# A change to a kernel

A Trainium2 kernel in raw Bass. Each change is traced through the code before it is run; then its result is given, and at the end why.

## The inputs

From the reference program:

~~~python
D_MODEL = 2048
BATCH = 1
SEQ = 256
DEPTH = 1
N_DIFF_HEADS = 8
DIFF_QK_DIM = 64
DIFF_V_DIM = 2 * DIFF_QK_DIM
N_DSA_HEADS = 8
DSA_HEAD_DIM = 128
N_IDX_HEADS = 16
IDX_DIM = 64
INDEX_TOPK = 256
D_FF = ((8 * D_MODEL // 3 + 255) // 256) * 256
ROPE_THETA = 500000.0
ROPE_FRACTION = 4
Q_BLOCK = 128
ADA_CHUNKS = 6
RMS_EPS = 1e-6
DIFF_Q = N_DIFF_HEADS * 2 * DIFF_QK_DIM
DIFF_K = N_DIFF_HEADS * 2 * DIFF_QK_DIM
DIFF_V = N_DIFF_HEADS * DIFF_V_DIM
DSA_Q = N_DSA_HEADS * DSA_HEAD_DIM
DSA_K = DSA_HEAD_DIM
DSA_V = DSA_HEAD_DIM
IDX_Q = N_IDX_HEADS * IDX_DIM
IDX_K = IDX_DIM
IDX_W = N_IDX_HEADS
PROJ_SIZES = (DIFF_Q, DIFF_K, DIFF_V, DSA_Q, DSA_K, DSA_V, IDX_Q, IDX_K, IDX_W)
PROJ_TOTAL = sum(PROJ_SIZES)
MIX_WIDTH = DIFF_V + N_DSA_HEADS * DSA_HEAD_DIM
GRID_W = 64
N_META = 16
EPS = 1e-6
NEG_INF = -1e30
NA_HEADS = 8
NA_HEAD_DIM = 128
NA_WIN_ROWS = 8
NA_WIN_COLS = 16
NA_COL_BLOCK = 16
NA_KEY_COLS = NA_COL_BLOCK + NA_WIN_COLS
MLA_HEADS = 8
MLA_Q_RANK = 512
def setup_inputs(seed=0):
    out = dict(first_inputs(seed))
    for name, value in second_inputs(seed + 1).items():
        if name != "x":
            out[name + "_2"] = value
    return out
def setup_inputs(seed=0):
    import zlib
    import numpy as np
    out = dict(_drawn_inputs(seed))
    spreads = {}
    factors = {'g_ffn_post': 3.429,
     'lambda_q1': 8.0,
     'na_q_g_2': 3.783,
     'na_k_g_2': 3.006,
     'na_meta_bias_2': 11.905,
     'mla_cq_g_2': 4.405,
     'mla_q_g_2': 4.319,
     'mla_k_g_2': 4.763,
     'conv_b_2': 30.433,
     'na_rpb_2': 5.655,
     'na_out_g_2': 2.758,
     'mla_out_g_2': 2.79,
     'ffn_norm_g_2': 4.083}
    for name, (base, spread) in spreads.items():
        noise = np.random.default_rng([zlib.crc32(name.encode()), seed]).standard_normal(out[name].shape)
        drawn = base * np.exp(spread * noise) if base else spread * noise
        out[name] = __import__('jax').numpy.asarray(drawn.astype(out[name].dtype))
    for name, factor in factors.items():
        out[name] = (out[name] * factor).astype(out[name].dtype)
    return out
~~~

## The kernel

This version passes the check below. Parts that the changes do not touch are left out, as marked.

~~~python
from contextlib import ExitStack
import math
import numpy as np
import concourse.bass as bass
from concourse import mybir
from concourse.alu_op_type import AluOpType as ALU
F32 = mybir.dt.float32
F32R = mybir.dt.float32r
I32 = mybir.dt.int32
ACT = mybir.ActivationFunctionType
AX = mybir.AxisListType.X
P = 128
D = 2048
KT = D // P
S = 256
# ... lines 16 to 20 left out
COLS = 512
UK = 4
RAW = 4
SPLIT = 2
# ... lines 25 to 60 left out
def constants():
# ... lines 62 to 85 left out
    p = np.arange(P)
# ... lines 87 to 92 left out
    positions = np.concatenate([META + np.arange(S), [META - 1], np.arange(META - 1)]).astype(np.float32)
# ... lines 94 to 103 left out
FREED_NA = BLOCKS_NA - 11
FREED_OUT2 = BLOCKS_OUT2 - 11
FREED_ALL = BLOCKS_ALL - 22
# ... lines 107 to 112 stand in the diff
UNIT_OUT1 = UNIT_INDEX + 4 * (ADA_OUT1 - ADA_INDEX)
def in1_unit(part, n):
    return 19 * part + (n // 2 * 4 + (3 if n % 2 else 1) if n < 8 else 8 + n)
def in1_width(n):
    return PROJ1 - 10 * COLS if ORDER_IN1[n] == 10 else COLS
# ... lines 118 to 121 left out
def ada_unit_at(s, q):
    if s >= ADA_INDEX:
        return UNIT_INDEX + 4 * (s - ADA_INDEX) + q
    part, half = divmod(s - ADA_IN1, 2)
# ... lines 126 to 131 left out
class Count:
    def __init__(self, at=0):
        self.at, self.i, self.per = at, None, 0
# ... lines 135 to 138 left out
        self.at, self.i = self.start + self.per * times, None
    def value(self, more=0, every=1):
        n = (self.at + more) // every
        return n if self.i is None or not self.per else n + self.i * (self.per // every)
    def rounds(self):
        return self.value(RAW, RAW)
class Chain:
    def __init__(self, eng, sem):
        self.eng, self.sem, self.n = eng, sem, Count()
    def __call__(self, *links):
        for ins in links:
            ins.then_inc(self.sem, 1)
        self.n.at += len(links)
        self.eng.wait_ge(self.sem, self.n.value())
def program(nc, a):
    with ExitStack() as ctx:
# ... lines 155 to 157 left out
        def place(name, shape, dt=F32, at=None):
            size = 4 * int(np.prod(shape[1:]))
            if at is None:
                at, cursor[0] = cursor[0], (cursor[0] + size + 31) // 32 * 32
            return nc.alloc_sbuf_tensor_at(name, shape, dt, offset=at)
# ... lines 163 to 194 left out
        rstd = place("rstd", [P, 4])
# ... lines 196 to 218 left out
        (proj, rope1, posf, causal, vtok, score, relu, selbias, ikk, dout, sheets, turned), end = over(
# ... lines 220 to 222 left out
        assert end <= arena_end, end - arena_end
        vtok_at, sheets_at = arena + 4 * (43 * S + 6 * S + S + 3 * P), end - 12288
        assert vtok_at + 8 * D <= end - 12288 - 4 * 8 * S
# ... lines 226 to 228 left out
        rows_x = place("rows_x", [64, S], at=vtok_at + 4 * 2 * 9 * P)
        (rope_s, rope_c), _ = over(sheets_at, ("rope_s", [P, 2, 2, S]), ("rope_c", [P, 2, 2, S]))
# ... lines 231 to 236 stand in the diff
                                           ("branch_a_ssq", [P, 2, S]))
        branch_f_ssq = place("branch_f_ssq", [P, 2, S], at=x_lo_at + 4 * D)
        res2_ssq = place("res2_ssq", [P, 2, NC], at=arena)
        (proj2, vtok2, sheets2, turned2, na_out, mla_out), end = over(
            arena, ("proj2", [P, 43, N2]), ("vtok2", [P, 3, 8, P]), ("sheets2", [P, 3, 2, N2]),
            ("turned2", [P, 2, 3 * S]), ("na_out", [P, 8, NC]), ("mla_out", [P, 8, NC]))
        assert end <= arena_end, end - arena_end
        sq_wide = place("sq_wide", [P, 7, N2], at=end - 4 * 8 * NC)
        stat2 = place("stat2", [16, 2, N2], at=end - 4 * 2 * 8 * NC - 4 * 2 * 3 * S)
# ... lines 246 to 253 left out
        bank = [ctx.enter_context(nc.psum_tensor(f"bank{i}", [P, COLS], F32)) for i in range(8)]
# ... lines 255 to 262 left out
        tile_done = sem("tile_done")
        bank_freed = sem("bank_freed")
        up_freed = sem("up_freed")
        ada_cols = sem("ada_cols")
        ada_copied = sem("ada_copied")
# ... lines 268 to 281 left out
        n_sq, n_col, n_rstd, n_bc, n_app, n_hi, n_lo = (sem("norm_" + s) for s in (
            "squared", "summed", "rstd", "spread", "applied", "high", "low"))
        r_sin, r_cos, r_sum, r_out = sem("rope_sin"), sem("rope_cos"), sem("rope_summed"), sem("rope_copied")
# ... lines 285 to 310 left out
        norms, at = {}, dict(sq=0, col=0, presum=0, norm=0, group=0, use=0, split=0)
        def norm(name, n, dim, groups, uses, split=False, presum=None, given=None, shared=None, direct=0,
# ... lines 313 to 316 left out
            tiles = 0 if given is not None else sum(len(g) for g in groups) + (shared is not None)
# ... lines 318 to 324 left out
        def g_col(v, rows=P):
            return vec[0:rows, v:v + 1]
        def one(rows=P):
# ... lines 328 to 352 left out
        for part, first_tile in (("na_q0", 0), ("na_q1", 4), ("na_k0", 8), ("na_k1", 12)):
# ... lines 354 to 376 left out
            return bank[1 if g % 2 else 3] if g < 16 else bank[4 * (g % 2) + 3]
        def square_ring(name):
# ... lines 379 to 384 stand in the diff
            if name == "diff":
# ... lines 386 to 391 stand in the diff
            return n["first"][what] + {"norm": 1, "group": len(n["groups"]), "use": len(n["uses"]),
                                       "split": len(n["uses"]), "col": 1 if n["presum"] is not None else
                                       sum(len(g) for g in n["groups"]) + (n["shared"] is not None)}[what]
        def pair(k):
            return rope1[:, k, :].unsqueeze(1).broadcast_to([P, 2, S])
        RA, RB, RM = cst[:, C_RA:C_RA + P], cst[:, C_RB:C_RB + P], cst[0:64, C_RM:C_RM + 64]
        turns1 = [(rows_x[:, :], rope1[0:64, 5, :], rope1[0:64, 4, :], cst[0:64, C_RX:C_RX + 64], None, rows_x[:, :])]
        turns1 += [(x, pair(k + 1), pair(k), rot, None, x) for x, k, rot in (
# ... lines 400 to 403 left out
        def rope_buf(which, ring, src):
            if which == "one":
                b = (rope_s if ring == 0 else rope_c)
# ... lines 407 to 413 stand in the diff
            if buf is rope_s or buf is rope_c:
                v = buf[0:rows, r % 2, :, :]
                return v if len(src.shape) == 3 else buf[0:rows, r % 2, 0, :]
            return buf[0:rows, r % 2, 0:width]
        K16 = [(4 * q, 4) for q in range(4)]
        K_O = K16[2:] + K16[:2]
        K44 = [(4 * q, 4) for q in range(8)] + [(32 + 3 * q, 3) for q in range(4)]
        FOUR = [P] * 4
        TAIL1 = [P, P, PROJ1 - 42 * P]
# ... lines 423 to 431 left out
        def _(sp):
            u = Count()
            def load(src, nk, ncol):
# ... lines 435 to 437 left out
                if u.at >= RAW:
                    sp.wait_ge(raw_free[slot], u.value(0, RAW))
                dst = raw[slot][:, 0:nk * ncol].rearrange("p (k c) -> p k c", k=nk)
                sp.dma_start(dst, src).then_inc(raw_loaded[slot], 16)
# ... lines 442 to 504 left out
            sp.wait_ge(tile_done, 4 + 4 * (BLOCKS_OUT1 + 22 + 4))
# ... lines 506 to 528 left out
        def _(pool):
# ... lines 530 to 539 left out
            def presum(name, src):
                both, n = norms[name]["presum"], norms[name]["n"]
                pool.wait_ge(n_presum, added_up.value())
                chain(pool.tensor_tensor(both[:, 1, 0:n], src, src, ALU.mult))
                pool.tensor_tensor(both[:, 0, 0:n], both[:, 0, 0:n], both[:, 1, 0:n], ALU.add).then_inc(n_presum, 1)
                added_up.at += 1
            def presum_blocks(name, buf, freed):
                n = norms[name]["n"]
                with pool.Fori(0, 3) as i:
                    added_up.enter(i, 4)
                    chain.n.enter(i, 4)
                    for m in range(4):
                        pool.wait_ge(bank_freed, 4 + 4 * freed + i * 4 + m + 1)
# ... lines 553 to 587 left out
            def rotate_cos(which, after):
                steps, first = TURNS[which]
                after()
                for j, (src, _, cos, _, _, _) in enumerate(steps):
                    r = first + j
                    if r >= 2:
                        pool.wait_ge(r_out, r - 1)
                    pool.tensor_tensor(rope_at(rope_buf(which, 1, src), r, src), src, cos,
                                       ALU.mult).then_inc(r_cos, 1)
            def add_branch(name, branch, first):
                for t in range(KT):
# ... lines 599 to 601 left out
                    pool.tensor_tensor(x_res[:, t, 0:S], x_res[:, t, 0:S], branch[:, t, :],
                                       ALU.add).then_inc(added, 1)
            for r, (src, sin, cos, _, _, _) in enumerate(turns1):
                pool.wait_ge(rows_in[r], 16 * (2, 8, 8, 8, 4)[r])
                if r >= 2:
                    pool.wait_ge(r_sum, r - 1)
                    pool.wait_ge(r_out, r - 1)
# ... lines 609 to 624 left out
            pool.wait_ge(tile_done, 4 + 4 * BLOCKS_IN1 + 1)
# ... lines 626 to 629 left out
            pool.wait_ge(tile_done, 4 + 4 * (BLOCKS_OUT1 + 22))
# ... lines 631 to 633 left out
            pool.wait_ge(ada_copied, 24)
# ... lines 635 to 647 left out
            pool.wait_ge(tile_done, 4 + 4 * BLOCKS_IN2)
# ... lines 649 to 653 left out
            rotate_cos("query", lambda: pool.wait_ge(bank_freed, 4 + 4 * (FREED_IN2 + 4)))
            pool.wait_ge(tile_done, 4 + 4 * BLOCKS_UP)
            pool.wait_ge(n_col, norm_end("na_out", "col"))
            presum_heads("mla_out", mla_out, 24, 4)
            pool.wait_ge(r_sum, len(turns1) + 9)
# ... lines 659 to 661 left out
            pool.wait_ge(tile_done, 4 + 4 * BLOCKS_NA + 1)
# ... lines 663 to 666 left out
        def _(act):
            d, su, t, ad, ur = Count(), Count(), Count(4), Count(), Count()
            def split(width=UK * COLS, skip=0, used=0, tiles=None):
                ur.at += skip
                slot, ps = ur.at % RAW, d.at % SPLIT
                act.wait_ge(raw_loaded[slot], ur.rounds() * 16)
                if tiles is not None and d.at >= SPLIT - 1:
                    act.wait_ge(tile_done, t.value(tiles))
                elif used:
                    act.wait_ge(split_used, su.value(used))
                act.activation(w_hi[ps][:, 0:width], raw[slot][:, 0:width], ACT.Copy).then_inc(hi_ready, 1)
                d.at += 1
# ... lines 679 to 681 left out
            def split_block(units, skip=0, width=UK * COLS, behind=UK * COLS, before=None):
                for j in range(1, units + 1):
                    if before:
                        before(j)
# ... lines 686 to 694 stand in the diff
                with act.Fori(0, times) as i:
                    for c, per in zip(counts, pers):
# ... lines 697 to 700 left out
            def load_pack(j, done):
                for name, row, rows in PACKS[j]:
# ... lines 703 to 707 left out
                    src = a[name].rearrange("a b c -> a (b c)") if len(a[name].shape) == 3 else a[name]
# ... lines 709 to 717 left out
            act.dma_start(pos_i[:, :], a["positions"][0:1, :].broadcast_to([P, S])).then_inc(pos_in, 16)
            for j, name in enumerate(("lambda_q1", "lambda_k1", "lambda_q2", "lambda_k2")):
                act.dma_start(lam_in[:, j, :], a[name][0:1, :].broadcast_to([P, 64])).then_inc(lam_in_s, 16)
# ... lines 721 to 724 left out
            for g in range(KT // 2):
                act.wait_ge(x_turned, g + 1)
                act.activation(x_res[:, 2 * g:2 * g + 2, 0:S], bank[g % 2][:, :].rearrange(
                    "p (t n) -> p t n", t=2), ACT.Copy).then_inc(x_copied, 1)
            def take_row(s):
# ... lines 730 to 734 left out
                act.activation(ada_acc[:, :], bank[7][:, :], ACT.Copy).then_inc(ada_rows, 1)
            def take_columns(s):
                act.wait_ge(ada_cols, s + 1)
                act.activation(mod[:, 4 * ADA_ORDER[s]:4 * ADA_ORDER[s] + 4], bank[7][:, 0:4],
                               ACT.Copy).then_inc(ada_copied, 1)
            def take_ada(sums=bank[4][:, 0:4]):
                act.wait_ge(ada_cols, ad.value(1))
                act.activation(mod[:, bass.ds(ad.value() * 4, 4)], sums, ACT.Copy).then_inc(ada_copied, 1)
# ... lines 743 to 749 left out
            act.dma_start(mbias[:, :, 1:META + 1], src.unsqueeze(0).broadcast_to([P, 8, META])).then_inc(mb_in, 16)
# ... lines 751 to 753 left out
            def sines(first, tables):
                for j, dst in enumerate(tables):
                    act.wait_ge(angle_ready, first + j + 1)
                    act.activation(dst, dst, ACT.Sin).then_inc(rope_ready, 1)
            def square_into(name, j, src):
# ... lines 759 to 763 left out
                act.activation(ring[0:src.shape[0], j % slots, 0:n["n"]], src, ACT.Square).then_inc(n_sq, 1)
# ... lines 765 to 786 left out
            def gather(r, rows, tiles, dst):
                for j in range(4):
                    for g in range(32 // rows):
                        act.dma_start(dst[32 * j + rows * g:32 * j + rows * g + rows, :, :],
                                      proj[64 * g:64 * g + rows, tiles + j:tiles + 8:4, :]).then_inc(rows_in[r], 16)
            def scatter(r, rows, tiles, src, one=None):
                act.wait_ge(r_out, r + 1)
# ... lines 794 to 799 left out
            def rope_rows(n):
                done = {3: 2, 4: 3, 6: 5, 8: 7, 10: 9}
                if n in done:
                    act.wait_ge(bank_freed, 4 + 4 * (33 + done[n]))
# ... lines 804 to 811 left out
                elif n == 7:
                    act.wait_ge(r_out, 1)
# ... lines 814 to 817 left out
                elif n == 8:
                    gather(3, 16, T_DK, rows_d[:, 2:4, :])
                elif n == 9:
                    scatter(1, 16, T_IQ, rows_iq)
                elif n == 10:
                    scatter(2, 16, T_DQ, rows_d[:, 0:2, :])
                    gather(4, 32, T_SQ, rows_sq)
            for u in range(44):
# ... lines 826 to 828 left out
                if part < 3 and n >= 9:
                    highs("attn_pre", 4 * part + 4 + 2 * (n - 9), 4 * part + 6 + 2 * (n - 9))
                if u < 43:
                    ur.at = in1_unit(*divmod(u + 1, 11))
                    split(UK * in1_width((u + 1) % 11), tiles=0)
                if n == 6:
                    take_row(ADA_IN1 + 2 * part)
                if part == 3:
                    rope_rows(n)
                if part == 0:
# ... lines 839 to 849 stand in the diff
            for h in range(16):
                act.wait_ge(i_scored, h + 1)
                if h >= 2:
                    act.wait_ge(i_added, h - 1)
                act.activation(relu[:, h % 2, :], bank[h % 4][:, 0:3 * P], ACT.Relu).then_inc(i_relu, 1)
                if h in (3, 12):
                    take_columns(ADA_INDEX + h // 8)
                elif h == 8:
                    take_row(ADA_INDEX + 1)
# ... lines 859 to 876 left out
            def copy_turned(g):
# ... lines 878 to 883 left out
                if g < 16:
                    act.activation(turned[:, s, 0:3 * P], bank[4 * s + 2][:, 0:3 * P], ACT.Copy).then_inc(h_copied, 1)
                else:
                    act.activation(turned2[:, s, 0:COLS], bank[4 * s + 2][:, :], ACT.Copy)
                    act.activation(turned2[0:META, s, COLS:COLS + S], bank[4 * s + 3][0:META, 0:S],
                                   ACT.Copy).then_inc(h_copied, 1)
            def take_out(g):
                act.wait_ge(h_out, g + 1)
                b, h = out_bank(g), g % 8
                dst, src = {"diff": (dout[:, h, :], b[:, 0:S]), "dsa": (x_hi[:, 8 + h, 0:S], b[:, 0:S]),
                            "na": (na_out[:, h, 0:S], b[:, S:2 * S]),
                            "mla": (mla_out[:, h, 0:S], b[:, S:2 * S])}[kind(g)]
                act.activation(dst, src, ACT.Copy).then_inc(h_taken, 1)
# ... lines 897 to 926 left out
            def take_branch(branch, i, m, ssq):
                if ssq:
                    act.wait_ge(tile_done, t.value(m + 1))
# ... lines 930 to 949 left out
            def mlp1(i, before=None, with_ada=False):
# ... lines 951 to 958 left out
                for m in range(4):
                    act.wait_ge(up_freed, 4 + i * 4 + m + 1)
                    act.activation(hid_hi[:, bass.ds(i * 4 + m, 1), :].rearrange("p a n -> p (a n)"),
                                   gpad[:, m, 0:S], ACT.Copy).then_inc(hid_high, 1)
# ... lines 963 to 966 left out
            act.wait_ge(tile_done, 4 + 4 * (BLOCKS_OUT1 + 22))
# ... lines 968 to 975 left out
            for g in range(KT // 8):
                act.wait_ge(x_turned, 8 + g + 1)
                act.activation(x_res[:, 8 * g:8 * g + 8, S:N2], bank[5 + g % 2][:, 0:8 * META].rearrange(
                    "p (t n) -> p t n", t=8), ACT.Copy).then_inc(x_copied, 1)
# ... lines 980 to 987 left out
            def meta_turned(q):
# ... lines 989 to 991 left out
                act.activation(mrow_t[0:META, 2, :], bank[6][0:META, 16:24], ACT.Copy).then_inc(m_copied, 1)
            def in2_squares(i, name, part=None):
                act.wait_ge(bank_freed, 4 + 4 * (FREED_IN2 - 8 + i))
                squares(name, part=part)
            for i, j in enumerate(ORDER_IN2):
# ... lines 997 to 1008 left out
                tail = in2_width(i) < COLS
# ... lines 1010 to 1013 left out
                if i == 0:
                    act.wait_ge(n_lo, norm_end("mix", "split"))
                    act.dma_start(tmp[0:64, 1, :], a["positions_2"][0:1, :].broadcast_to([64, N2])).then_inc(pos2_in, 16)
            def latents_high():
                for k in range(6):
                    act.wait_ge(n_app, norms["latent"]["first"]["use"] + k + 1)
                    act.activation(x_hi[:, 8 + k, :], latents[k], ACT.Copy).then_inc(lat_high, 1)
            heads(16, 24, latents_high)
            def take_queries(j):
                for m in range(4):
                    rows = 64 if m % 2 else P
                    act.wait_ge(tile_done, t.value(m + 1))
                    square_into("mla_q", 4 * j + m, bank[m][0:rows, 0:N2])
                    act.activation(proj2[0:rows, 4 * j + m, :], bank[m][0:rows, 0:N2], ACT.Identity,
                                   scale=g_col(V_MQR, 64) if m % 2 else g_col(V_MQN)).then_inc(bank_freed, 1)
# ... lines 1029 to 1044 left out
            def out2(_, before=None, prep=False):
                for q in range(2):
# ... lines 1047 to 1049 left out
                    if prep and q == 0:
                        act.wait_ge(bank_freed, 4 + 4 * FREED_UP)
# ... lines 1052 to 1061 left out
            for m in range(4):
                act.wait_ge(bank_freed, 4 + 4 * (FREED_NA + 3) + m + 1)
                square_into("ffn2", m, x_res[:, 12 + m, 0:NC])
            def mlp2(i, before=None):
                split_block(4, before=before)
                for m in range(4):
                    act.wait_ge(hid_low, (i + 11) * 4 + m + 1)
                    act.wait_ge(tile_done, t.value(m + 1))
                    act.activation(gpad[:, m, 0:1], bank[m][:, S:S + 1], ACT.Copy)
                    act.activation(gpad[:, m, 1:S + 1], bank[m][:, 0:S], ACT.Copy).then_inc(bank_freed, 1)
# ... lines 1072 to 1079 left out
                for m in range(4):
                    act.wait_ge(up_freed, 4 + (i + 11) * 4 + m + 1)
                    act.activation(hid_hi[:, bass.ds(i * 4 + m, 1), :].rearrange("p a n -> p (a n)"),
                                   gpad[:, m, 0:S], ACT.Copy).then_inc(hid_high, 1)
# ... lines 1084 to 1092 left out
            for q in range(8):
# ... lines 1094 to 1096 left out
                act.activation(out_tok[:, q % 2, :], bank[4 + q % 2][:, :], ACT.Copy).then_inc(y_copied, 1)
# ... lines 1098 to 1103 left out
        def _(dve):
            d, ur = Count(), Count()
            chain = Chain(dve, dve_chain)
            def rest(width=UK * COLS):
                slot, ps = ur.at % RAW, d.at % SPLIT
                dve.wait_ge(hi_ready, d.value(1))
# ... lines 1110 to 1121 left out
            def ada_unit(q, acc_free):
# ... lines 1123 to 1126 left out
                else:
                    dve.wait_ge(raw_free[(ur.at - 2) % RAW], ur.value(2, RAW))
# ... lines 1129 to 1143 left out
            prod = lam_in[:, 0:4:2, :]
            chain(dve.tensor_tensor(prod, lam_in[:, 0:4:2, :], lam_in[:, 1:4:2, :], ALU.mult))
            dve.tensor_reduce(lamv[:, 0:2], prod, AX, ALU.add).then_inc(lam_summed, 1)
# ... lines 1147 to 1154 left out
            def modulation(lo, hi, blocks_done):
                dve.wait_ge(ada_copied, blocks_done)
                chain(dve.tensor_tensor(mod[:, lo:hi], mod[:, lo:hi], vec[:, lo:hi], ALU.add))
            def modulate_quarter(part):
                dve.wait_ge(ada_copied, 2 * part + 2)
# ... lines 1160 to 1166 left out
            def statistics(name, half=None):
                n = norms[name]
                first, cols, groups = n["first"], n["n"], len(n["groups"])
# ... lines 1170 to 1205 left out
            def apply(name, k0=0, k1=None, add=False):
                n = norms[name]
                first, k1 = n["first"], len(n["uses"]) if k1 is None else k1
                def low(k):
# ... lines 1210 to 1214 left out
                    else:
                        dve.scalar_tensor_tensor(lo, t, shift, hi, ALU.add, ALU.subtract).then_inc(n_lo, 1)
                seen = -1
                for k, use in list(enumerate(n["uses"]))[k0:k1]:
                    g, src, gcol = use[0:3]
                    if g != seen:
                        dve.wait_ge(n_bc, first["group"] + (g | 1 if name == "diff" else g) + 1)
# ... lines 1222 to 1224 left out
                    rows = src.shape[0]
                    dst = tmp[:, (first["split"] + k) % 2, 0:n["n"]] if n["split"] else use[3]
                    dve.scalar_tensor_tensor(dst, src, gcol, spread_row(name, g, rows, n["n"]), ALU.mult,
                                             ALU.mult).then_inc(n_app, 1)
                    if add and k - 1 in DVE_ADDS:
                        dve.wait_ge(n_app, first["use"] + k)
                        dve.tensor_tensor(x_res[:, k - 1, 0:S], x_res[:, k - 1, 0:S], n["uses"][k - 1][1],
                                          ALU.add).then_inc(added_dve, 1)
                    if n["split"] and k > k0:
                        low(k - 1)
# ... lines 1235 to 1240 stand in the diff
            def quarters(name, last=4):
                return lambda q: apply(name, 4 * q, 4 * q + 4) if q < last else None
            def ada_beside(s, q):
# ... lines 1244 to 1251 left out
                for k in range(4):
                    w = raw[at_ % RAW][:, k * COLS:(k + 1) * COLS]
                    c_ = csilu[:, 4 * q + k:4 * q + k + 1]
                    if q == 0 and k == 0:
                        ins = dve.tensor_scalar(acc_beside[:, :], w, c_, None, ALU.mult)
                    else:
                        ins = dve.scalar_tensor_tensor(acc_beside[:, :], w, c_, acc_beside[:, :], ALU.mult, ALU.add)
# ... lines 1259 to 1261 left out
            def add_rows(r):
                src = turns1[r][0]
                dve.wait_ge(r_sum, r + 1)
                dve.wait_ge(r_cos, r + 1)
                dve.tensor_tensor(src, turned_at(r, src), rope_at(rope_c, r, src), ALU.add).then_inc(r_out, 1)
            ur.at = in1_unit(0, 0)
            rest(UK * in1_width(0))
            for u in range(44):
# ... lines 1270 to 1272 left out
                if u < 43:
                    ur.at = in1_unit(*divmod(u + 1, 11))
                    rest(UK * in1_width((u + 1) % 11))
                if u == 11:
                    dve.wait_ge(bank_freed, 4 + 4 * 11)
                if part:
                    tail = in1_width(n) < COLS
# ... lines 1280 to 1292 stand in the diff
            add_rows(3)
            def take_values(first, count, width, dst, meta=None):
                for j in range(count):
# ... lines 1296 to 1299 left out
                    dve.tensor_copy(dst(j), b[:, 0:2 * P].rearrange("p (k c) -> p k c", k=2)).then_inc(v_copied, 1)
            dve.wait_ge(bank_freed, BLOCKS_IN1 * 4 + 4)
# ... lines 1302 to 1434 left out
            dve.wait_ge(bank_freed, 4 + 4 * BLOCKS_OUT1)
            apply("attn_post", add=True)
            statistics("ffn_pre")
            def mlp1(i, before=None, ada_block=None):
# ... lines 1439 to 1444 left out
                for m in range(4):
                    dve.wait_ge(tile_done, (BLOCKS_OUT1 + 2) * 4 + i * 8 + m + 1)
# ... lines 1447 to 1458 left out
            dve.wait_ge(bank_freed, 4 + 4 * (FREED_IN2 - 8))
            apply("ffn_post", add=True)
            statistics("mix")
            def bias_tiles(j0):
                for j in (j0, j0 + 1):
                    dve.wait_ge(bias_turned, j + 1)
                    dst = bias_na[:, :, :, :].rearrange("p h r c -> p (h r) c")[:, 8 * j:8 * j + 8, :]
                    dve.tensor_tensor(dst, bank[4 + j % 2][:, :].rearrange("p (r c) -> p r c", r=8),
                                      cst[:, C_COL:C_COL + 64].unsqueeze(1).broadcast_to([P, 8, 64]),
                                      ALU.add).then_inc(bias_ready, 1)
# ... lines 1469 to 1522 left out
            def rope_sin(r):
                src, sin = (turns2k + turns2q)[r - len(turns1)][0:2]
                dve.wait_ge(r_sum, r - 1)
                dve.tensor_tensor(rope_at(rope_s2, r, src), src, sin, ALU.mult).then_inc(r_sin, 1)
            def rope_add(r):
                src = (turns2k + turns2q)[r - len(turns1)][0]
                dve.wait_ge(r_sum, r + 1)
                dve.wait_ge(r_cos, r + 1)
                dve.tensor_tensor(src, turned_at(r, src), rope_at(rope_c2, r, src), ALU.add).then_inc(r_out, 1)
# ... lines 1532 to 1546 left out
            dve.wait_ge(bank_freed, 4 + 4 * (FREED_IN2 + 4))
# ... lines 1548 to 1583 left out
            def onto_residual(i, m, first, b):
                dve.wait_ge(tile_done, 4 + first + i * 4 + m + 1)
                t_ = (x_res[:, 4 * i + m, 0:b] if isinstance(i, int) else
                      x_res[:, bass.ds(i * 4 + m, 1), 0:b].rearrange("p a n -> p (a n)"))
                dve.tensor_tensor(t_, t_, bank[m][:, 0:b], ALU.add).then_inc(bank_freed, 1)
# ... lines 1589 to 1609 left out
            def mlp2(i, before=None):
# ... lines 1611 to 1617 left out
                for m in range(4):
                    rest()
                    dve.wait_ge(bank_freed, 4 + 4 * FREED_OUT2 + i * 4 + m + 1)
                    t_ = tmp[:, m % 2, 0:S]
# ... lines 1622 to 1630 left out
                for m in range(4):
                    dve.wait_ge(silu_ready, i * 4 + m + 1)
                    dve.wait_ge(tile_done, (BLOCKS_OUT2 + 2) * 4 + i * 8 + m + 1)
# ... lines 1634 to 1648 left out
        def _(pe):
            d, t, up, ur = Count(), Count(), Count(), Count()
            def loop(times, pers, body):
                with pe.Fori(0, times) as i:
                    for c, per in zip((d, t, ur, up), (*pers, 0)[0:4]):
                        c.enter(i, per)
                    body(i)
# ... lines 1656 to 1662 stand in the diff
                    if ready:
                        ready(j)
                    pe.wait_ge(raw_free[ur.at % RAW], ur.rounds())
                    wh, wl_ = (w[ps][:, 0:nk * width].rearrange("p (k c) -> p k c", k=nk) for w in (w_hi, w_lo))
# ... lines 1667 to 1677 stand in the diff
                                pe.wait_ge(n_lo, norms[tile_ready]["first"]["split"] + 4 * j + k + 1)
                            z = j == len(units) - 1 and k == nk - 1
                            pe.matmul(out, wh[:, k, c], hi(k0 + k), start=a0, stop=False)
                            pe.matmul(out, wh[:, k, c], lo(k0 + k), start=False, stop=False)
                            ins = pe.matmul(out, wl_[:, k, c], hi(k0 + k), start=False, stop=z)
                        if j == len(units) - 1:
                            ins.then_inc(tile_done, 1 if m < len(rows) - 1 else 5 - len(rows))
                    if j < len(units) - 1:
                        ins.then_inc(split_used, 1)
                    if last_unit or j < len(units) - 1:
                        d.at += 1
                        ur.at += step(j) if callable(step) else step
                if base:
                    up.at += 4
                else:
                    t.at += 4
            def xs(n):
                return (lambda k: x_hi[:, k, 0:n]), (lambda k: x_lo[:, k, 0:n])
# ... lines 1696 to 1699 left out
            def ada_quarter(s, q):
                if q == 0 and s:
                    pe.wait_ge(ada_copied, s)
# ... lines 1703 to 1735 left out
            def ada_sum(b, out=bank[4]):
                pe.wait_ge(raw_free[(ur.at - 1) % RAW], ur.value(3, RAW))
                pe.wait_ge(ada_copied, b)
# ... lines 1739 to 1741 left out
            def collect(name, part=None):
                n = norms[name]
                first, cols, width, groups = n["first"], n["n"], blocks(n["n"]), len(n["groups"])
# ... lines 1745 to 1760 left out
                else:
# ... lines 1762 to 1769 left out
                    for g, group in enumerate(n["groups"]):
                        for src in group:
# ... lines 1772 to 1775 left out
                            rows, c = src.shape[0], C_BAND + 15 - g
                            pe.matmul(sum_bank(name)[0:groups, 0:cols], cst[0:rows, c:c + groups],
                                      ring[0:rows, (j - first["sq"]) % ring.shape[1], 0:cols],
                                      start=j == first["sq"], stop=j == last).then_inc(n_col, 1)
                            j += 1
                    if n["shared"] is not None:
                        pe.wait_ge(n_sq, j + 1)
                        rows = n["shared"].shape[0]
                        pe.matmul(sum_bank(name)[0:groups, 0:cols], one(rows).broadcast_to([rows, groups]),
                                  ring[0:rows, (j - first["sq"]) % ring.shape[1], 0:cols], start=False,
                                  stop=True).then_inc(n_col, 1)
            def spread(name, g0=0, g1=None):
                n = norms[name]
                first, cols, width, groups = n["first"], n["n"], blocks(n["n"]), len(n["groups"])
                used = [u[0] for u in n["uses"]]
                pe.wait_ge(n_rstd, first["norm"] + 1)
                for g in range(g0, groups if g1 is None else g1):
                    if g >= 4 and name != "diff":
# ... lines 1794 to 1800 stand in the diff
                                        rstd_rows[0:groups, 0:cols], start=True, stop=True)
                    ins.then_inc(n_bc, 1)
            def sums(name):
# ... lines 1804 to 1808 left out
                    if j >= skip:
                        pe.wait_ge(n_lo, n["first"]["split"] + 4 * (j - skip) + 4)
                return ready
# ... lines 1812 to 1823 stand in the diff
            ada_quarter(1, 2)
            ada_quarter(1, 3)
            ada_columns(1)
            for u in range(44):
                part, n = divmod(u, 11)
                if n == 0:
                    pe.wait_ge(n_lo, norms["attn_pre"]["first"]["split"] + 4 * part + 4)
# ... lines 1831 to 1837 stand in the diff
                    s = ADA_IN1 + 2 * part + 1
                    last = ada_unit_at(s, 3)
                    pe.wait_ge(raw_free[last % RAW], last // RAW + 1)
                    pe.wait_ge(ada_copied, s)
                    for j in range(4):
# ... lines 1843 to 1851 stand in the diff
                    ins.then_inc(packs_turned, 1)
            def rotate(which):
                steps, first = TURNS[which]
                for j, (src, _, _, rot, idn, dst) in enumerate(steps):
                    r = first + j
                    pe.wait_ge(r_sin, r + 1)
                    if r >= 2:
                        pe.wait_ge(r_out, r - 1)
                    out = bank[4 + r % 2][0:dst.shape[0], 0:int(np.prod(dst.shape[1:]))]
                    flat = lambda x: x.rearrange("p t n -> p (t n)") if len(x.shape) == 3 else x
                    ins = pe.matmul(out, rot, flat(rope_at(rope_buf(which, 0, src), r, src)), start=True,
                                    stop=idn is None)
                    if idn is not None:
                        pe.wait_ge(r_cos, r + 1)
                        ins = pe.matmul(out, idn, flat(rope_at(rope_buf(which, 1, src), r, src)), start=False,
                                        stop=True)
                    ins.then_inc(r_sum, 1)
            def turn_values(first, tiles, meta, beside=None):
                for j, src in enumerate(tiles):
# ... lines 1871 to 1875 left out
                        pe.transpose(b[0:META, 2 * P:3 * P], src[:, S:N2], ident)
                    for k in range(2):
                        ins = pe.transpose(b[:, P * k:P * k + P], src[:, P * k:P * k + P], ident)
                    ins.then_inc(v_turned, 1)
                    if beside is not None:
                        beside(j)
            ada_quarter(ADA_INDEX, 0)
            pe.wait_ge(bank_freed, BLOCKS_IN1 * 4 + 4)
            turn_values(0, [proj[:, T_DV + h, :] for h in range(8)] + [proj[:, T_SV, :]], False,
                        lambda j: ada_quarter(ADA_INDEX, j // 3 + 1) if j % 3 == 1 else None)
            pe.wait_ge(r_out, 4)
            for b in range(2):
# ... lines 1888 to 1893 left out
            for h in range(16):
# ... lines 1895 to 1900 left out
                if h == 2:
                    ada_columns(ADA_INDEX)
                elif 4 <= h < 8:
                    ada_quarter(ADA_INDEX + 1, h - 4)
# ... lines 1905 to 2028 left out
            pe.wait_ge(ada_copied, ADA_OUT1)
# ... lines 2030 to 2034 left out
            def mlp1(i, tile_ready=None, ada_block=None):
                dense(K16, FOUR, *xs(S), S, tile_ready=tile_ready, step=1 if ada_block is None else 2)
                if ada_block is not None:
                    pe.wait_ge(up_freed, up.value(4))
# ... lines 2039 to 2072 left out
            def in2_beside(i, q):
# ... lines 2074 to 2095 left out
                elif i == 7 and q == 3:
                    pe.wait_ge(bank_freed, 4 + 4 * (FREED_IN2 - 1))
# ... lines 2098 to 2102 left out
            pe.wait_ge(bank_freed, 4 + 4 * FREED_IN2)
# ... lines 2104 to 2108 left out
            def rotate2(r):
                src, _, _, rot, _, dst = (turns2k + turns2q)[r - len(turns1)]
                pe.wait_ge(r_sin, r + 1)
                pe.wait_ge(r_out, r - 1)
                pe.matmul(turned_at(r, dst), rot, rope_at(rope_s2, r, src), start=True, stop=True).then_inc(r_sum, 1)
# ... lines 2114 to 2137 left out
            def out2_beside(i, q):
# ... lines 2139 to 2143 left out
                if i == 0 and q == 1:
                    pe.wait_ge(bank_freed, 4 + 4 * FREED_UP)
# ... lines 2146 to 2156 left out
                elif i == 3:
                    pe.wait_ge(rq_ready, 1)
                    pe.wait_ge(r_out, R2 + 9)
# ... lines 2160 to 2163 left out
            pe.wait_ge(bank_freed, 4 + 4 * FREED_NA)
# ... lines 2165 to 2178 left out
            pe.wait_ge(bank_freed, 4 + 4 * FREED_ALL)
# ... lines 2180 to 2205 left out
~~~

## The check

Each version is built for the chip and then run in the instruction-level simulator with its race detector on. The run must end, and the outputs must be finite and agree with the reference within bounds. A version can fail by a data race, a semaphore race, a deadlock, NaN or inf, wrong values, a read of memory that it has not written, or a refusal by the build. The simulator fills memory that was never written with NaN and refuses most reads of bytes that still belong to an earlier tile. The race detector takes semaphore waits and drains, with what follows from them, as order. Queue order serves between TensorE's matmuls and transposes, except in the row-tile case below; on another engine it does not order a compute instruction's write after an earlier compute instruction's read, whatever the distance. It also counts as data races, when nothing orders them, two engines on one PSUM bank and 32-partition quadrant, reads included; two matmuls from different row tiles of one tiling mode into one bank and quadrant; and two Pool instructions in which different Q7 cores both read or both write the same 16 partitions, the cores being counted from each operand's start partition. A wait on an engine's compute instruction covers its earlier compute instructions. Most reads of SBUF or PSUM bytes last written under another tensor's name are refused, padding included.

## Change 1, to the kernel above

~~~diff
--- before.py
+++ after.py
@@ -107,6 +107,7 @@
 VEC_LOADS = sum(2 if n in ("mla_q_g_2", "mla_k_g_2") else 1 for p in PACKS[1:] for n, _, _ in p)
 ORDER_IN2 = [0, 1, 2, 3, 6, 7, 4, 5]
 ORDER_IN1 = [10, 8, 9, 0, 1, 2, 3, 6, 7, 4, 5]
+IN1_BANKS = 6
 ADA_ORDER = [0, 4, 1, 5, 2, 6, 3, 7, *range(8, 24)]
 ADA_IN1, ADA_INDEX, ADA_HEADS, ADA_OUT1, ADA_MLP1 = 2, 10, 12, 16, 20
 UNIT_INDEX = 4 * 19
@@ -231,6 +232,7 @@
         xtok = place("xtok", [P, 2, D], at=vtok_at)
         (packs, lam_in, pos_i), _ = over(sheets_at, ("packs", [P, 4, P]), ("lam_in", [P, 4, 64]),
                                          ("pos_i", [P, S], I32))
+        norm_row = place("norm_row", [P, S], at=end - 4 * 2 * 3 * P)
         staged = [place(f"staged{i}", [P, UK * COLS], at=(x_hi_at if i < 4 else arena) + 8192 * (i % 4))
                   for i in range(8)]
         (branch_a, branch_a_ssq), _ = over(arena, ("branch_a", [P, KT, S]),
@@ -379,6 +381,8 @@
             return sq if name == "diff" else sq_wide if norms[name]["n"] == N2 and name != "mix" else sq4
         def column_bank(b):
             return bank[(7, 6, 4)[b]]
+        def in1_bank(u, m):
+            return bank[(4 * u + m) % IN1_BANKS]
         def sum_bank(name):
             return bank[5 if name == "diff" else 7]
         def spread_row(name, g, rows, n):
@@ -386,6 +390,8 @@
                 return bank[4 + g // 2][0:rows, S * (g % 2):S * (g % 2) + n]
             if name == "na_out":
                 return bank[6][0:rows, 0:n]
+            if name == "attn_pre":
+                return (bank[5] if g is None else norm_row)[0:rows, 0:n]
             return bank[5 if len(norms[name]["groups"]) == 1 else 7 - g % 4][0:rows, 0:n]
         def norm_end(name, what):
             n = norms[name]
@@ -407,7 +413,7 @@
                 return b
             return rope_s2 if ring == 0 else rope_c2
         def turned_at(r, dst):
-            b = bank[4 + r % 2][0:dst.shape[0], 0:int(np.prod(dst.shape[1:]))]
+            b = bank[(6, 6, 7, 6)[r] if r < 4 else 4 + r % 2][0:dst.shape[0], 0:int(np.prod(dst.shape[1:]))]
             return b.rearrange("p (t n) -> p t n", t=2) if len(dst.shape) == 3 else b
         def rope_at(buf, r, src):
             rows, width = src.shape[0], int(np.prod(src.shape[1:]))
@@ -686,9 +692,9 @@
                     w = width if units < 12 or j < 8 else 3 * COLS
                     split(w if j < units else behind, skip(j) if callable(skip) else skip, used=j - 1, tiles=0 if j == 1 else None)
                 su.at += units - 1
-            def take(m, fn, inc=1):
+            def take(m, fn, inc=1, b=None):
                 act.wait_ge(tile_done, t.value(m + 1))
-                fn(bank[m]).then_inc(bank_freed, inc)
+                fn(bank[m] if b is None else b).then_inc(bank_freed, inc)
             def loop(times, pers, body):
                 pers = (pers[0], pers[0] - pers[0] // pers[4], *pers[1:4])
                 counts = (d, su, t, ad, ur)
@@ -839,11 +845,12 @@
                     tail = in1_width(n) < COLS
                     for m, rows in enumerate(TAIL1 if tail else FOUR):
                         take(m, lambda b: act.activation(proj[0:rows, 4 * ORDER_IN1[n] + m, :], b[0:rows, 0:S],
-                                                         ACT.Copy), 2 if tail and m == 2 else 1)
+                                                         ACT.Copy), 2 if tail and m == 2 else 1, in1_bank(u, m))
                 t.at += 4
-                if u == 10:
+                if u == 4:
                     act.wait_ge(lam_summed, 1)
                     act.activation(lamv[:, 2:4], lamv[:, 0:2], ACT.Exp).then_inc(lam_exp, 1)
+                elif u == 13:
                     sines(0, [rope1[:, k, :] for k in range(4)])
             scatter(3, 16, T_DK, rows_d[:, 2:4, :])
             take_row(ADA_INDEX)
@@ -1235,6 +1242,8 @@
                 if n["split"]:
                     low(k1 - 1)
             statistics("attn_pre")
+            dve.wait_ge(n_bc, 1)
+            chain(dve.tensor_copy(norm_row[:, :], spread_row("attn_pre", None, P, S)))
             modulate_quarter(0)
             dve.wait_ge(x_copied, 8)
             apply("attn_pre", 0, 4)
@@ -1280,13 +1289,13 @@
                     for m, rows in enumerate(TAIL1 if tail else FOUR):
                         t_ = proj[0:rows, 4 * ORDER_IN1[n] + m, :]
                         dve.wait_ge(tile_done, 4 + 4 * u + m + 1)
-                        dve.tensor_tensor(t_, t_, bank[m][0:rows, 0:S], ALU.add).then_inc(
+                        dve.tensor_tensor(t_, t_, in1_bank(u, m)[0:rows, 0:S], ALU.add).then_inc(
                             bank_freed, 2 if tail and m == 2 else 1)
                 if part < 3 and n in (8, 9):
                     if n == 8:
                         modulate_quarter(part + 1)
                     apply("attn_pre", 4 * part + 4 + 2 * (n - 8), 4 * part + 6 + 2 * (n - 8))
-                if u == 10:
+                if u == 5:
                     lambdas()
                 if part == 3 and n in (6, 7, 9):
                     add_rows({6: 0, 7: 1, 9: 2}[n])
@@ -1656,7 +1665,7 @@
                     for c in (d, t, ur, up):
                         c.leave(times)
             def dense(units, rows, hi, lo, n, cols=None, width=COLS, step=1, last_unit=True, base=0, ready=None,
-                      bank7=None, tile_ready=None):
+                      bank7=None, tile_ready=None, banks=None, lag=4):
                 cols = cols or [P * m for m in range(len(rows))]
                 for j, (k0, nk) in enumerate(units):
                     ps = d.at % SPLIT
@@ -1667,11 +1676,12 @@
                     for m, r in enumerate(rows):
                         if j == 0:
                             free, c_ = (up_freed, up) if base else (bank_freed, t)
-                            pe.wait_ge(free, c_.value(m + 1))
+                            if lag == 4 or t.at + m + 5 > lag:
+                                pe.wait_ge(free, c_.value(m + 5 - lag))
                             if bank7 is not None and m == 3:
                                 pe.wait_ge(ada_copied, bank7)
                         c = slice(cols[m], cols[m] + r)
-                        out = bank[base + m][0:r, 0:n]
+                        out = (banks(m) if banks else bank[base + m])[0:r, 0:n]
                         for k in range(nk):
                             a0 = j == 0 and k == 0
                             if tile_ready and m == 0:
@@ -1794,7 +1804,7 @@
                         pe.wait_ge(n_app, first["use"] + len([u for u in used if u <= g - 4]))
                     if n["column"]:
                         for b, (b0, bn) in enumerate(width):
-                            ins = pe.matmul(spread_row(name, 0, P, cols)[:, b0:b0 + bn], rstd[0:bn, b:b + 1].broadcast_to([bn, P]),
+                            ins = pe.matmul(spread_row(name, None if name == "attn_pre" else 0, P, cols)[:, b0:b0 + bn], rstd[0:bn, b:b + 1].broadcast_to([bn, P]),
                                             ident[0:bn, 0:bn], start=True, stop=True)
                     else:
                         ins = pe.matmul(spread_row(name, g, P, cols), ident[0:groups, g:g + 1].broadcast_to([groups, P]),
@@ -1812,12 +1822,17 @@
             def rotate_rows(r):
                 src, _, _, rot, _, dst = turns1[r]
                 pe.wait_ge(r_sin, r + 1)
-                if r >= 2:
-                    pe.wait_ge(r_out, r - 1)
+                if r in (1, 3):
+                    pe.wait_ge(r_out, r if r == 1 else 2)
+                if r == 2:
+                    pe.wait_ge(ada_copied, ADA_INDEX)
+                if r == 4:
+                    pe.wait_ge(r_out, 3)
                 flat = rope_at(rope_s, r, src)
                 flat = flat.rearrange("p t n -> p (t n)") if len(flat.shape) == 3 else flat
-                pe.matmul(bank[4 + r % 2][0:dst.shape[0], 0:int(np.prod(dst.shape[1:]))], rot, flat, start=True,
-                          stop=True).then_inc(r_sum, 1)
+                out = turned_at(r, dst)
+                out = out.rearrange("p t n -> p (t n)") if len(out.shape) == 3 else out
+                pe.matmul(out, rot, flat, start=True, stop=True).then_inc(r_sum, 1)
             ada_quarter(1, 0)
             ada_quarter(1, 1)
             spread("attn_pre")
@@ -1831,7 +1846,8 @@
                 if n in (0, 2, 4, 6):
                     ada_quarter(ADA_IN1 + 2 * part, n // 2)
                 ur.at = in1_unit(part, n)
-                dense([K16[part]], TAIL1 if in1_width(n) < COLS else FOUR, *xs(S), S, width=in1_width(n))
+                dense([K16[part]], TAIL1 if in1_width(n) < COLS else FOUR, *xs(S), S, width=in1_width(n),
+                      banks=lambda m: in1_bank(u, m), lag=IN1_BANKS)
                 if n == 6:
                     ada_columns(ADA_IN1 + 2 * part)
                 if n == 7:
@@ -1843,9 +1859,9 @@
                         ins = pe.matmul(bank[7][:, j:j + 1], acc_beside[:, P * j:P * j + P], one(), start=True,
                                         stop=True)
                     ins.then_inc(ada_cols, 1)
-                if part == 3 and n in (5, 6, 8, 10):
-                    rotate_rows({5: 0, 6: 1, 8: 2, 10: 3}[n])
-                if u == 10:
+                if part == 3 and n in (5, 7, 8, 10):
+                    rotate_rows({5: 0, 7: 1, 8: 2, 10: 3}[n])
+                if u == 4:
                     pe.wait_ge(vec_in, 16 * VEC_LOADS)
                     for j in range(3):
                         ins = pe.transpose(bank[6][:, P * j:P * j + P], packs[:, 1 + j, :], ident)
~~~

### Trace

1. Hunks in order.
- `IN1_BANKS = 6`: a constant.
- `norm_row`: [P,256] fp32, placed at `end - 3072`.
- `in1_bank(u, m)`: bank (4u+m)%6.
- `spread_row`: for "attn_pre", bank 5 when g is None, otherwise norm_row.
- `turned_at`: banks 6,6,7,6 for r=0..3, bank 4 for r=4.
- ACT `take`: takes an optional bank. Part 0 drains use in1_bank.
- ACT: Exp moves from u=10 to u=4, the sines to u=13.
- DVE: waits n_bc, then copies bank 5 to norm_row. Its adds read in1_bank, and `lambdas` moves to u=5.
- PE `dense`: new `banks` and `lag`, which change the bank_freed wait.
- PE `spread`: passes None for attn_pre.
- `rotate_rows`: new waits on r_out and ada_copied, output through turned_at.
- PE loop: in1 dense with lag 6, rotation 1 at n=7 instead of 6, pack transposes at u=4 instead of 10.

2. Does norm_row overlap something live? turned is 2*3*128*4 = 3072 bytes, so norm_row starts at turned's base, which is sheets_at + 9216. The packs group ends at sheets_at + 2048 + 1024 + 1024 = +4096. rope_s and rope_c are 4096 bytes each and end at +8192. xtok ends below `end - 12288 - 8192` by the printed assert. norm_row's 1024 bytes fit inside turned, so no space is added. Its writer is the DVE `tensor_copy`, followed by the chain wait, and its readers are later DVE applies, the last at part 2, n=9. `turned` is written in the heads, after ACT has waited on i_added. The bytes are free.

3. Is the bank 5 copy ordered? PE writes bank 5 in spread and increments n_bc. DVE has `dve.wait_ge(n_bc, 1)`. PE next writes bank 5 as tile 5 (u=1, m=1). Before u=0 it waits `n_lo ... + 4`, and DVE produces those lows after the chained copy. That closes the WAR. The operand is legal: DVE may copy PSUM to SBUF, and the later apply reads x_res and norm_row, both starting at partition 0.

4. Do the lag 6 values match? The passing wait for tile i=4u+m was i+1, against 4 initial increments: tile i-4 freed gives 4+(i-4)+1. The new wait is `c_.value(m + 5 - lag)` = i-1 = 4+(i-6)+1, so tile i-6 is freed.
- u=0: m=0 and 1 do not wait, m=2 waits 1.
- u=1: banks 4,5,0,1 with waits 3,4,5,6.
- u=22: i=88..90, banks 4,5,0, waits 87..89.
- u=43: i=172..175, banks 4,5,0,1, waits 171..174.
Tail blocks have three tiles, and m=2 increments by 2, so the missing tile still counts. The bank of the missing tile 3 is simply not written.

5. Does u=0 lose cover from the four initial increments? Their producer is left out. The x transposes in banks 0 and 1 are covered, because DVE waits `x_copied, 8` before the lows that PE waits for. Nothing further can be decided there.

6. Are the increments of bank_freed ordered? ACT makes those of u=0..10. DVE waits `4 + 4 * 11` before its first. The order is unique.

7. The moved work: Exp on ACT at u=4 waits lam_summed, made before the loop. DVE `lambdas` at u=5 needs it, and ACT can reach it once block 4 is done. PE at u=4 waits vec_in. The pack loads are issued by ACT in left-out lines. Bank 6 is outside banks 0..5. The sines at u=13 precede the part 3 rotations. No printed line makes a cycle.

8. Rotations 0 and 1 share bank 6. Rotation 1 waits `r_out >= 1`, which add_rows(0) raises at DVE n=6; rotation 1 comes at PE n=7. add_rows(1) at DVE n=7 needs r_sum 2, which PE reaches after dense 40. Rotation 3 in bank 6 waits `r_out >= 2`, the read of rotation 1. ACT's scatter(1) at n=9 and scatter(2) at n=10 need r_out 2 and 3, both reachable.

9. Rotation 2 goes into bank 7 at u=41. Before it: s=9's columns are in bank 7 at n=7, and `pe.wait_ge(ada_copied, ADA_INDEX)` (10) covers their copy. Can ACT supply it? Iteration 42's split needs only block 41, done before the rotation. In parts 0..2, DVE at n=8 waits ada_copied for the odd column block, and the highs of n=9 depend on that, so the copy comes early enough. No deadlock here.

10. Who next writes bank 7 after rotation 2, and does it wait for rotation 2's reader? The reader is DVE add_rows(2), `turned_at(r, src)`, at the end of iteration u=42 (n=9), raising r_out to 3. PE after u=41: dense 42, dense 43, rotate_rows(3), then `ada_quarter(ADA_INDEX, 0)`. That sum is collected by take_row from `bank[7][:, :]`. So the quarter starts a full-bank write in bank 7, all quadrants.

11. Candidate orders for that write, one by one.
- ada_quarter's printed wait is `ada_copied, s` with s=10, already met at step 9.
- Dense 43's last bank_freed wait is 174 = 4+170, so tiles up to 169 (u=42, m=1). add_rows(2) follows tile 171 on DVE, so it is not covered.
- Dense 43's low weights come from `rest` at the head of DVE iteration 42, before add_rows(2).
- rotate_rows(3) waits `r_out` 2 and r_sin 4. Pool for r=3 waits r_sum 2, r_out 2 and rows_in[3], whose gather ACT issued at n=8.
- The load of unit 76 needs raw_free of unit 72 (n=7), earlier still.
- ACT's scatter(2) waits r_out 3, but PE waits on nothing ACT does after it.
- `pe.wait_ge(bank_freed, BLOCKS_IN1 * 4 + 4)` would cover add_rows(2) through block 43's increments, but it stands after the quarter.
The rest of ada_quarter's body is left out, so a further wait there cannot be excluded.

12. Before the change rotation 2 was in bank 4, so the quarter in bank 7 never met it. The read and the write now share bank 7 and its quadrants. The Trainium skill's PSUM page says that a TensorE write and a VectorE read of one bank and quadrant collide whatever the address, and the hardware does not arbitrate.

13. Rotation 4 uses bank 4 and waits r_out 3. Tile 172 was in bank 4. The call is left out, but the bank_freed wait after the loop precedes the index stage.

14. Weighing: the space, the lag arithmetic and the bank 5 copy hold. The fault met first is the unordered pair in bank 7: DVE's add_rows(2) read against PE's `ada_quarter(ADA_INDEX, 0)` write, which the detector would report whatever the timing. The forecast is a data race, with the unseen part of ada_quarter as the main doubt.

Verdict before the run: it fails with a data race (chance of passing: 30 in 100).

### Result

The version failed with a semaphore race.

~~~text
SemaphoreRace: Activation (I-1892) increments semaphore 121:bank_freed from 4 to 5 and is not ordered after PE (I-7647)'s wait for it >= 1, which can be met by Pool (I-1042) (incremented it to 4) and also by this update: on hardware the wait may pass after either.
~~~

## Trying a fix

The message sets PE's wait for `bank_freed` >= 1 against the Activation increment from 4 to 5. Pool alone had brought the count to 4. The Activation increment is the drain of tile 0, whose `take` waits only for `tile_done`. Before the change tile 0 itself waited for 1, so its drain came after that wait. With `lag=IN1_BANKS`, tiles 0 and 1 skip the wait through `t.at + m + 5 > lag`, and tile 2 is the first to wait, for 1. Tile 0 can be drained before that, ordered after neither PE's wait nor Pool's increment. The repair makes tile 0 wait for Pool's increment again; a wait for 1 keeps the six-bank lag. The bank 7 pair of steps 10 to 12 is also unguarded in the printed lines, so the quarter gets a wait for `r_out` 3.

~~~diff
--- before.py
+++ after.py
@@ -1677,6 +1677,6 @@
                         if j == 0:
                             free, c_ = (up_freed, up) if base else (bank_freed, t)
-                            if lag == 4 or t.at + m + 5 > lag:
-                                pe.wait_ge(free, c_.value(m + 5 - lag))
+                            ahead = m + 5 - lag if lag == 4 or t.at + m + 5 > lag else 1
+                            pe.wait_ge(free, c_.value(ahead))
                             if bank7 is not None and m == 3:
                                 pe.wait_ge(ada_copied, bank7)
@@ -1896,4 +1896,5 @@
                     if beside is not None:
                         beside(j)
+            pe.wait_ge(r_out, 3)
             ada_quarter(ADA_INDEX, 0)
             pe.wait_ge(bank_freed, BLOCKS_IN1 * 4 + 4)
~~~

Tiles 0 to 2 now each wait for 1, met by Pool's increment, and every drain follows tile 0's wait; later waits keep their values. The wait for `r_out` 3 puts add_rows(2) before the bank 7 write. DVE reaches it with block 42 and rotation 2 done, so no cycle forms. What remains is a second hidden fault, likeliest in the moved bank 6 transposes or in left-out readers of banks 4 and 5. Chance of passing: 70 in 100.

The patched version failed with a data race.

~~~text
PsumBankConflict: PSUM bank conflict (core 0): DVE READ(bank6) and the earlier PE WRITE(bank6) both use PSUM bank 6, partitions 0-31, and nothing orders them: the earlier instruction is PE instruction #2250 and engine DVE is only synchronized with PE instructions through #2242. Two engines may not access one 2048-byte PSUM bank within the same 32-partition quadrant at the same time, reads included and whether or not their bytes overlap (here partitions 0-127 on PE and 0-127 on DVE): the bank is one single-ported RAM per partition and the hardware does not arbitrate. On trn2 the NEFF runs to completion and NRT reports TRAINIUM_NC_ERROR_TYPE_PSUM_COLLISION (NRT_EXEC_COMPLETED_WITH_ERR, code 1004), a colliding read can return corrupted data and a colliding Activation or DVE write is mostly dropped; measured for every pairing of a PE write, an Activation read or write and a DVE read or write in one block, clean across quadrants and across banks. Order the two with a semaphore wait, or put them on different banks. (neuron-cc's scheduler fences such pairs, in a pass concourse does not run;
~~~

### A second try, on top of the first

The first fault is gone, and one that it hid now shows. DVE reads bank 6, partitions 0-127, while PE instruction #2250 has written there and DVE is synchronized only through #2242. The likely pair is DVE's `add_rows(3)` and the value transposes of `turn_values`. `turned_at` puts rotation 3 in bank 6; before the change it was in bank 5. `add_rows(3)` waits for `r_sum` 4, which is likely #2242. PE then runs `ada_quarter(ADA_INDEX, 0)`, likely four matmuls, and two transposes per value tile, so #2250 ends the second tile; its bank stands in a left-out line. PE's wait for `BLOCKS_IN1 * 4 + 4` ends with block 43's adds, and `add_rows(3)` comes after them. PE has to wait for `r_out` 4 before `turn_values`. Banks 0 to 5 hold in1 tiles then, and bank 7 the quarter, so a wait serves better than another bank.

~~~diff
--- before.py
+++ after.py
@@ -1899,4 +1899,5 @@
             ada_quarter(ADA_INDEX, 0)
             pe.wait_ge(bank_freed, BLOCKS_IN1 * 4 + 4)
+            pe.wait_ge(r_out, 4)
             turn_values(0, [proj[:, T_DV + h, :] for h in range(8)] + [proj[:, T_SV, :]], False,
                         lambda j: ada_quarter(ADA_INDEX, j // 3 + 1) if j % 3 == 1 else None)
~~~

The read of rotation 3 now ends before any value transpose, whichever bank it takes. DVE raises `r_out` to 4 straight after its loop, needing only `r_sum` 4 and `r_cos` 4, both reachable without later PE work, so no cycle arises. PE already waited for 4 after these transposes. The doubt is whether #2250 is that transpose, and whether rotation 4 or a later stage meets another moved bank. Chance of passing: 80 in 100.

The patched version passed the check.

The run confirms the patched version under the check; it was not run on a chip. Only the wait for `r_out` 4 changed, so the bank 6 pair is borne out, though the transposes' bank was a guess at left-out lines. The patch cures; the quarter and transposes no longer overlap DVE's reads of rotations 2 and 3. The `r_out` 3 wait was never tested alone. The try's sentence that banks 0 to 5 hold in1 tiles is false for banks 2 and 3: block 43 has no tile there, and both are drained once `bank_freed` has reached 4+4*43. Whether rotation 3 could go there cannot be told, since the banks of the value transposes are left out.

## Why change 1 failed

For a wait for at least a count, an increment that it did not count, and that could meet it in place of one that it counted, is safe only when ordered after the wait or after the increments that it counted. In the passing kernel `pe.wait_ge(free, c_.value(m + 1))` stood before tile 0, so ACT's drain, which follows that tile's `tile_done`, was safe.

The second fault has its own rule: a wait on a reader's compute instruction covers its earlier compute instructions and none after the increment it waits for. The last reader of rotation 3 stands after the last add of the loop, so a full `bank_freed` says nothing of it. Bank 5 kept that rotation clear before the change.

Harm on a chip from the first fault is unclear: what Pool's count protects is left out.

The trace in hindsight. Step 5 met the place and left it: "Does u=0 lose cover from the four initial increments?" It weighed only memory cover for the banks, not which increments can meet the wait. Step 4 had written "m=0 and 1 do not wait", which is the fault itself; the value 1 of the next tile stays in the patched version. Step 6 then closed with "The order is unique" after comparing ACT with DVE, leaving out Pool, whose starting count lies under the same semaphore.

Step 14 said that the lag arithmetic holds. The bank distances do, but the threshold 1 in u=0 comes too late. Step 14 also ranked the bank 7 pair first; the wait in u=0 comes far earlier. The first run reported only the wait in u=0, and every later run had the added wait for `r_out` 3, so no run shows that pair. From the printed lines it looks real, with the body of `ada_quarter` left out.

Step 8 placed rotation 3 in bank 6 and checked the read before it, not who writes the bank next. Step 10 asked that question for bank 7 alone. Asked for bank 6, it leads past the loop to `turn_values`, whose bank is not printed. The patched version waits there for `r_out` 4.

To carry over. When a ring gets deeper and its free-slot wait is skipped or lowered for the first tiles, list each threshold that the semaphore's starting count alone can meet, and check that every consumer's increment which the wait does not count is ordered after that wait or after the starting increments that it counts. A wait that takes in those starting increments, placed before the first tile, is one way to get this. For each result moved to another bank, find the next access to that bank and quadrant from another engine than the last reader's, and what orders it after that reader.
